# Hybrid block of state-space, mLSTM and product-key expert layers

A Trainium2 kernel in Tile, and a series of changes to it. Each change is traced through the code, then its result is given.

`front` computes the state-space branch, four mLSTM heads and their gates, and `peer` computes the product-key expert layer. Accurate fp32 products split each operand into `F32R` high and low parts, and `mm3` accumulates three matmuls in PSUM. In the head loop `weights` fills a `pm` tile with exponentials on ScalarE, VectorE multiplies the scores in, and TensorE sums the values. `peer`'s main loop walks 128 keys: it forms the gated weights `w`, splits `w` and `raw`, accumulates into `op_`, and gathers expert rows with `GP.indirect_dma_start` for the first 128 tokens. Tiles take slots of tagged pools at their first write, data edges are tracked automatically, and `inorder` also pins Vector instructions once `loop[0]` is set.

## The inputs

The reference program's inputs, by name, type and shape:

~~~text
x: float32 [1, 512, 1024]
meta_tokens: float32 [16, 1024]
norm1_g: float32 [1, 1024]
w_in: float32 [1, 1024, 4608]
ssm_a_re: float32 [1, 32, 64]
ssm_a_im: float32 [1, 32, 64]
ssm_log_dt: float32 [1, 32]
ssm_b_re: float32 [1, 32, 64, 16]
ssm_b_im: float32 [1, 32, 64, 16]
ssm_c_re: float32 [1, 32, 16, 64]
ssm_c_im: float32 [1, 32, 16, 64]
ssm_d: float32 [1, 512]
ssm_w_glu: float32 [1, 512, 512]
ssm_b_glu: float32 [1, 512]
w_ssm_out: float32 [1, 512, 1024]
ml_conv_w: float32 [1, 4, 1024]
ml_conv_b: float32 [1, 1024]
ml_wq: float32 [1, 256, 4, 4]
ml_wk: float32 [1, 256, 4, 4]
ml_wv: float32 [1, 256, 4, 4]
ml_w_if: float32 [1, 3072, 8]
ml_b_if: float32 [1, 8]
ml_norm_g: float32 [1, 1024]
ml_skip: float32 [1, 1024]
w_ml_out: float32 [1, 1024, 1024]
w_out: float32 [1, 1024, 1024]
norm2_g: float32 [1, 1024]
peer_w_q: float32 [1, 1024, 2048]
peer_sub_keys: float32 [1, 8, 2, 128, 128]
peer_u: float32 [1, 16384, 1024]
peer_v: float32 [1, 16384, 1024]
final_norm_g: float32 [1024]
~~~

## The kernel

This version passes the check below. Parts that the changes do not touch are left out, as marked.

~~~python
import math
from contextlib import ExitStack
import numpy as np
import concourse.bass as bass
import concourse.tile as tile
from concourse import mybir
from concourse.masks import make_identity
from concourse._compat import with_exitstack
F32 = mybir.dt.float32
F32R = mybir.dt.float32r
BF16 = mybir.dt.bfloat16
F16 = mybir.dt.float16
I32 = mybir.dt.int32
U32 = mybir.dt.uint32
AF = mybir.ActivationFunctionType
OP = mybir.AluOpType
AX = mybir.AxisListType
PSUM = bass.MemoryType.PSUM
DRAM = bass.MemoryType.DRAM
P = 128
D = 1024
NK = D // P
NM = 16
S = 512
T = NM + S
NT = S // P
EPS = 1e-6
G = 32
NP_ = G // 2
CH = 16
L = 8
NC_ = T // L
NCR = S // L
H = 4
DH = 256
PH = 8
NKEY = 128
TOPK = 16
NSEG = 2 * PH
NEG = -3.0e38
CNT = [TOPK // (a + 1) for a in range(TOPK)]
NCAND = sum(CNT)
TB = 32
PAR = (("g1", 8), ("a_re", 16), ("a_im", 16), ("log_dt", 16), ("b_glu", 4), ("conv_w", 32), ("conv_b", 8),
       ("mnorm_g", 8), ("skip", 8), ("ssm_d", 4), ("wqkv", 96), ("wk4", 128))
PARB = (("b_re", 256), ("b_im", 256), ("c_re", 256), ("c_im", 256))
TWO_PI = 2.0 * math.pi
MAGIC = 12582912.0
def f32(ap):
    return ap.bitcast(F32)
@with_exitstack
def tile_hybrid_block(ctx: ExitStack, tc: tile.TileContext, a: dict, out: bass.AP, dbg: dict | None = None):
    nc = tc.nc
    V, A, PE, GP, SY = nc.vector, nc.scalar, nc.tensor, nc.gpsimd, nc.sync
    def dump(name, ap):
        if dbg is not None and name in dbg:
            SY.dma_start(dbg[name], ap)
    cst = ctx.enter_context(tc.tile_pool(name="cst", bufs=1))
    dram = ctx.enter_context(tc.tile_pool(name="dram", bufs=1, space=DRAM))
    ident = cst.tile([P, P], F32, name="ident")
    make_identity(nc, ident)
    def split(hi, lo, src, eng=V):
        A.activation(hi, src, AF.Copy)
        return eng.tensor_tensor(lo, src, f32(hi), op=OP.subtract)
    def mm3(ps, lh, ll, rh, rl, first, last, pin=None):
        i_ = PE.matmul(ps, lh, rh, start=first, stop=False)
        if pin:
            pin(i_)
        PE.matmul(ps, lh, rl, start=False, stop=False)
        return PE.matmul(ps, ll, rh, start=False, stop=last)
    def rsqrt(o, e, t, p):
        i_ = V.tensor_scalar(o.bitcast(I32), e.bitcast(I32), -0.5, float(0x5f3759df), op0=OP.mult, op1=OP.add)
        V.tensor_tensor(t, o, o, op=OP.mult)
        V.tensor_tensor(t, t, e, op=OP.mult)
        V.tensor_scalar(p, t, 0.375, -1.25, op0=OP.mult, op1=OP.add)
        V.tensor_tensor(t, t, p, op=OP.mult)
        V.scalar_tensor_tensor(o, t, 1.875, o, op0=OP.add, op1=OP.mult)
        V.tensor_tensor(t, o, o, op=OP.mult)
        V.scalar_tensor_tensor(t, t, -0.5, e, op0=OP.mult, op1=OP.mult)
        return i_, V.scalar_tensor_tensor(o, t, 1.5, o, op0=OP.add, op1=OP.mult)
    def rsqrt_cols(pool, ms, n, tag, scale=1.0, more=None):
        e = pool.tile([P, n], F32, name=f"{tag}e", tag=f"{tag}e")
        if more is not None:
            V.scalar_tensor_tensor(e, ms, EPS, more, op0=OP.add, op1=OP.add)
        elif scale == 1.0:
            V.tensor_scalar(e, ms, EPS, None, op0=OP.add)
        else:
            V.tensor_scalar(e, ms, scale, EPS, op0=OP.mult, op1=OP.add)
        o = pool.tile([P, n], F32, name=f"{tag}o", tag=f"{tag}o")
        t = pool.tile([P, n], F32, name=f"{tag}t", tag=f"{tag}t")
        p = pool.tile([P, n], F32, name=f"{tag}p", tag=f"{tag}p")
        rsqrt(o, e, t, p)
        return o
    h2d = dram.tile([S, D], F32, name="h2d")
    gds = dram.tile([P // TB, P, NKEY, TB], F32, name="gds")
    x0 = cst.tile([P, D], F32, name="x0")
    qt01 = cst.tile([P, 2, S], F32, name="qt01")
    xnp = ctx.enter_context(tc.tile_pool(name="xnp", bufs=4))
    xh, xl, blanks = front(tc, a, dbg, cst, dram, xnp, ident, h2d, gds, x0, qt01, dump, split, mm3, rsqrt, rsqrt_cols)
    peer(tc, a, out, dbg, cst, dram, xh, xl, blanks, ident, h2d, gds, x0, qt01, dump, split, mm3, rsqrt_cols)
def front(tc, a, dbg, cst, dram, xnp, ident, h2d, gds, x0, qt01, dump, split, mm3, rsqrt, rsqrt_cols):
    nc = tc.nc
    V, A, PE, GP, SY = nc.vector, nc.scalar, nc.tensor, nc.gpsimd, nc.sync
    es = ExitStack()
    with es:
        lng = es.enter_context(tc.tile_pool(name="lng", bufs=1))
        wp = es.enter_context(tc.tile_pool(name="wp", bufs=2))
        sm = es.enter_context(tc.tile_pool(name="sm", bufs=1))
        ps = es.enter_context(tc.tile_pool(name="ps", bufs=4, space=PSUM))
        pt = es.enter_context(tc.tile_pool(name="pt", bufs=4, space=PSUM))
        phase = {}
        nblk = [0]
        NG = 20
        def half(name, slot, shape=(P, 4, T), dt=F32):
            pool = phase["pool"] if slot[0] == "p" else lng
            return pool.tile(list(shape), dt, tag=slot, name=name)
        def pmm(name, shape=(P, 512)):
            return ps.tile(list(shape), F32, tag="mm", name=name)
        def ptr(name, shape=(P, 512)):
            return pt.tile(list(shape), F32, tag="tr", name=name)
        def quart(name, shape=(P, 2, T), dt=F32):
            return phase["q"].tile(list(shape), dt, tag="q", name=name)
        def wblock(src, name, nk=NK):
            raw = wp.tile([P, NK, P], F32, tag="wraw", name=f"{name}_w", bufs=2)
            SY.dma_start(raw[:, :nk] if len(src.shape) == 3 else raw.rearrange("p (b k) n -> p b k n", b=2), src)
            hi = wp.tile([P, NK, P], F32R, tag="whi", name=f"{name}_h")
            lo = wp.tile([P, NK, P], F32R, tag="wlo", name=f"{name}_l")
            nblk[0] += 1
            i_ = split(hi[:, :nk], lo[:, :nk], raw[:, :nk], GP if nblk[0] == 2 or nblk[0] > NG + 8 or 12 < nblk[0] <= NG and nblk[0] % 2 else V)
            if nblk[0] > NG + 6 and blank:
                blanks.append(later(SY.dma_start(blank.pop(0), zero.unsqueeze(1).to_broadcast([P, 2, D])), i_))
            return hi, lo
        def later(ins, on):
            tc.add_manual_dep(ins.ins, on.ins.name, mybir.DependencyInfo(
                mybir.DependencyClass.Sync, mybir.DependencyReason.SCHED_ONLY), reason="order")
            return ins
        def small(name, shape, src=None, eng=None, dt=F32):
            t = sm.tile(list(shape), dt, name=name)
            if src is not None:
                (eng or GP).dma_start(t, src)
            return t
        def tt(o, x, y, op, eng=V):
            return eng.tensor_tensor(o, x, y, op=op)
# ... lines 144 to 156 left out
        par = sm.tile([P, sum(n for _, n in PAR)], F32, name="par")
# ... lines 158 to 171 left out
        phase["pool"] = p5.enter_context(tc.tile_pool(name="p5", bufs=1))
# ... lines 173 to 183 left out
        GP.affine_select(bmask, bmask, pattern=[[4, 32], [0, 4]], compare_op=OP.is_ge, fill=0.0, base=3,
                         channel_multiplier=-1)
        def blockdiag(o, w, b0, nb, eng=GP):
            sh = [P, nb, 32, 4]
            tt(o.rearrange("p b (n d) -> p b n d", d=4), w[:, b0:b0 + nb].unsqueeze(2).to_broadcast(sh),
               bmask.unsqueeze(1).to_broadcast(sh), OP.mult, eng)
# ... lines 190 to 193 left out
        xnh = [xnp.tile([P, 4, T], F32R, tag="xn", name=f"xnh{j}") for j in range(2)]
        xnl = [xnp.tile([P, 4, T], F32R, tag="xn", name=f"xnl{j}") for j in range(2)]
# ... lines 196 to 205 left out
        CT = [slice(max(i, 0), i + P) for i in range(NM - P, T, P)]
# ... lines 207 to 220 left out
        def sp(name, shape=(P, NP_)):
            return sm.tile(list(shape), F32, name=name)
# ... lines 223 to 238 left out
        PI_ = float(np.nextafter(np.float32(math.pi), np.float32(0)))
# ... lines 240 to 253 left out
        def cmul(o_r, o_i, x_r, x_i, y_r, y_i, t, eng=V):
            tt(o_r, x_r, y_r, OP.mult, eng)
            tt(t, x_i, y_i, OP.mult, eng)
            tt(o_r, o_r, t, OP.subtract, eng)
            tt(o_i, x_r, y_i, OP.mult, eng)
            tt(t, x_i, y_r, OP.mult, eng)
            tt(o_i, o_i, t, OP.add, eng)
# ... lines 261 to 284 left out
        def proj(hi, lo, ps_, rhs, nk=NK):
            for k in range(nk):
                rh, rl = rhs(k)
                i_ = PE.matmul(ps_, hi[:, k], rh, start=k == 0, stop=False)
                first = i_ if k == 0 else first
                PE.matmul(ps_, hi[:, k], rl, start=False, stop=False)
                PE.matmul(ps_, lo[:, k], rh, start=False, stop=k == nk - 1)
            return first
        ut = half("ut", "mix1", (P, 4, L, NC_))
        ud = dram.tile([G * CH, L, NC_], F32, name="ud")
# ... lines 295 to 342 left out
        def every(x):
            return x.unsqueeze(2).to_broadcast(sh) if x.shape[-1] == CH else x.unsqueeze(3).to_broadcast(sh)
# ... lines 345 to 347 left out
        outers = [x for o, a_, b_, c_, d_, op in outers for x in (
            (o, every(a_), every(b_), OP.mult), (t3, every(c_), every(d_), OP.mult), (o, o, t3, op))]
        def outer(on):
            for _ in range(2):
                later(tt(*outers.pop(0)), on)
        xmt, xct = [], []
        def xmproj(b):
# ... lines 355 to 364 left out
            return i_
        def conv(b, on):
            xm, xc = xmt[b // 4][:, b % 4], xct[b // 4][:, b % 4]
            for s_ in (1, 2, 3):
                later(V.scalar_tensor_tensor(xc[:, s_:], xm[:, :T - s_], convw[:, b, 3 - s_:4 - s_], xc[:, s_:],
                                             op0=OP.mult, op1=OP.add), on)
            sg = zero[:, :T]
            A.activation(sg, xc, AF.Sigmoid)
            tt(xc, xc, sg, OP.mult)
        l1 = [half(f"l1{x}", f"pB{x}", (P, NP_, P)) for x in "ri"]
        def l1part(x):
            for q in range(4):
                p = ptr(f"l1p{x}{q}", (P, 4, P))
                for k in range(4):
                    PE.transpose(p[:, k], w1[x][:, 4 * q + k].rearrange("p l c -> p (l c)"), ident)
                A.copy(l1[x][:, 4 * q:4 * q + 4], p)
# ... lines 381 to 392 left out
        def gkpart(q):
            for x in range(2):
                for r in range(4):
                    PE.matmul(gp_[32 * r:32 * r + 32, q], gkd[:, 2 + x, 4 * q + r].rearrange("p g c -> p (g c)"),
                              w1[x][:, 4 * q + r].rearrange("p l c -> p (l c)"), start=x == 0, stop=x == 1)
        mix = [half("mix0", "mix0", (P, 4, S))]
        def gsgate(b, w=None):
            hi, lo = w or wblock(a["w_in"][20 + b], f"wgs{b}")
            p = pmm(f"gs{b}")
            for k in range(NK):
                mm3(p, hi[:, k], lo[:, k], xnh[k // 4][:, k % 4, NM:], xnl[k // 4][:, k % 4, NM:], k == 0, k == NK - 1)
            o = mix[b // 4][:, b % 4]
            i_ = tt(o, p, nt[:, NM:], OP.mult)
            A.activation(o, o, AF.Sigmoid)
            return i_
# ... lines 408 to 428 left out
        def turn(o, v, sg):
            for x in range(2):
                tt(o[:, x], v[:, x], phs[0], OP.mult)
                tt(sct, v[:, 1 - x], phs[1], OP.mult)
                i_ = tt(o[:, x], o[:, x], sct, OP.add if (x == 0) == (sg < 0) else OP.subtract)
            return i_
# ... lines 435 to 467 left out
        for q in range(2):
# ... lines 469 to 474 left out
            for i in range(8):
                for x in range(2):
                    for r in range(2):
                        m = slice(64 * r, 64 * r + 64)
                        PE.matmul(yps[r][:, i], l3[x][m, 8 * q + i].rearrange("p l c -> p (l c)"),
                                  st[m, x, 8 * q + i, 1:NC_ - 1], start=False, stop=i == 7 and x == 1)
            for r in range(2):
                A.copy(ys[:, 16 * q:16 * q + 16].rearrange("p (i r) n -> p r i n", r=2)[:, r], yps[r])
        mix.append(half("mix1", "mix1", (P, 4, S)))
        gsgate(4)
        wg56 = [wblock(a["w_in"][20 + b], f"wgs{b}") for b in (5, 6)]
        yd = dram.tile([L, G, CH, NCR], F32, name="yd")
        yt = half("yt", "pBi", (P, 4, L, NCR))
        for t_ in range(L):
            SY.dma_start(yd[t_].rearrange("g c n -> c g n"), ys[t_ * CH:(t_ + 1) * CH])
        for t_ in range(L):
            SY.dma_start(yt[:, :, t_], yd[t_].rearrange("(q g) c n -> (g c) q n", q=4))
# ... lines 492 to 495 left out
        gp = [ptr(f"gate{h}", (P, 264)) for h in range(2)]
        for k in range(0, 16, 4):
            xk = (xct if k < 8 else xmt)[k % 8 // 4]
            for h in range(2):
                for r in range(4):
                    i_ = PE.matmul(gp[h][32 * r:32 * r + 32], wgt[:, k + r], xk[:, r, h * 264:(h + 1) * 264],
                                   start=k == 0, stop=k == 12)
                    if r:
                        tc.keep_in_program_order(i_)
        gsum = rwf[:, 3]
        for h in range(2):
            A.activation(gsum[:, h * 264:(h + 1) * 264], gp[h], AF.Identity, bias=bif)
        lip = [ptr(f"lip{h}", (H, 264)) for h in range(2)]
        rwb = half("rwb", "pE")
# ... lines 510 to 513 left out
        XC = [0, P, 2 * P, 3 * P, T - P]
# ... lines 515 to 539 left out
        ST = [0] + [NM + i * P for i in range(NT)] + [T]
# ... lines 541 to 546 left out
        dump("mr", mr)
        tt(li, li, fl, OP.subtract)
        mud = dram.tile([H, S], F32, name="mud")
        em = z_
        tt(amu, fl, mr, OP.subtract)
        SY.dma_start(mud, amu[:, NM:])
        A.activation(em, mr, AF.Exp, scale=-1.0)
        dv = small("dv", (H, NT + 1))
        V.memset(dv, 0.0)
        for b in range(5, NK):
            gsgate(b, wg56.pop(0) if wg56 else None)
        dump("ys_pre", yt)
        yg = half("yg", "pCr", (P, 4, S))
        A.activation(yg, yt.rearrange("p q l n -> p q (l n)"), AF.Gelu_apprx_tanh)
        ygh, ygl = half("ygh", "pCi", (P, 4, S), F32R), half("ygl", "pD0", (P, 4, S), F32R)
        for q in range(4):
            split(ygh[:, q], ygl[:, q], yg[:, q])
        y2h, y2l = half("y2h", "pD1", (P, 4, S), F32R), half("y2l", "pAi", (P, 4, S), F32R)
        for b in range(4):
# ... lines 566 to 569 left out
            proj(hi, lo, p, lambda k: [ygh[:, k], ygl[:, k]], 4)
            sg = half(f"sglu{b}", ("pBr", "pBi")[b % 2], (P, S))
            A.activation(sg, p, AF.Sigmoid, bias=bglu[:, b:b + 1])
            tt(yg[:, b], yg[:, b], sg, OP.mult)
            lo_ = split(y2h[:, b], y2l[:, b], yg[:, b])
        dump("ys_glu", yg)
        for b in range(NK):
# ... lines 577 to 583 left out
        def zproducts(h):
            ps_ = [(ptr, pmm)[i // 2](f"z{h}{i}", (P, DH)) for i in range(NT)]
            for kk in range(2):
                hi, lo = (x.rearrange("p (k c) n -> p k (c n)", c=2) for x in wblock(
                    a["w_z"][h, kk].rearrange("p k (c n) -> p (k c) n", c=2), f"wz{h}{kk}"))
                for i in range(NT):
                    c = slice(NM + i * P, NM + (i + 1) * P)
                    for k in range(4):
                        mm3(ps_[i], xnh[kk][:, k, c], xnl[kk][:, k, c], hi[:, k], lo[:, k],
                            kk == 0 and k == 0, kk == 1 and k == 3)
            return ps_
        zps = {0: zproducts(0)}
        cb = small("cb", (P, 20, H))
        cbp = ptr("cbp", (P, 20, H))
        def slot(j, i):
            return i * (i + 1) // 2 + j
        crs = half("crs", "pAi")[:H]
# ... lines 601 to 616 left out
        phase["pool"] = pm_.enter_context(tc.tile_pool(name="pmh", bufs=2, reuse_waits="tile"))
        phase["q"] = pm_.enter_context(tc.tile_pool(name="pmq", bufs=12, reuse_waits="tile"))
        zs_ = {}
        def zgate(h):
            ps_ = zps.pop(h) if h in zps else zproducts(h)
            zs_[h] = quart(f"zs{h}", (P, NT, DH))
            for i in range(NT):
                A.activation(zs_[h][:, i], ps_[i], AF.Sigmoid, scale=root[:, i + 1:i + 2])
        qk_, v_ = {}, {}
        def queries(h):
            bd = phase["q"].tile([P, 2, P], F32, tag="bd", name=f"bdq{h}", bufs=2)
            blockdiag(bd, wqk, 2 * h, 2)
            qt = quart(f"qt{h}")
            for kk in range(2):
                b = 2 * h + kk
                p = pmm(f"q{h}{kk}")
                PE.matmul(p, bd[:, kk], xct[b // 4][:, b % 4, NM:], start=True, stop=True)
                A.copy(qt[:, kk, NM:], p)
            qk_[h] = qt
        def values(h):
            bd = phase["q"].tile([P, 2, P], F32, tag="bd", name=f"bdv{h}", bufs=2)
            blockdiag(bd, wqkv[:, 2], 2 * h, 2)
            vt = quart(f"vt{h}", (P, NT, DH + 1))
            vm = phase["q"].tile([P, DH + 1], F32, tag="vm", name=f"vm{h}", bufs=H)
# ... lines 641 to 662 left out
        cmask = small("cmask", (P, P))
        GP.memset(cmask, 0.0)
        GP.affine_select(cmask, cmask, pattern=[[1, P]], compare_op=OP.is_ge, fill=-1.0e30, base=0,
                         channel_multiplier=-1)
        gm = [half(f"gm{j}", f"xmt{j}", (P, 4, S)) for j in range(2)]
        def gmgate(b, on=None):
            hi, lo = wblock(a["w_in"][28 + b], f"wgm{b}")
            p = (pmm, ptr)[b % 2](f"gm{b}")
            first = proj(hi, lo, p, lambda k: [x[k // 4][:, k % 4, NM:] for x in (xnh, xnl)])
            if on is not None:
                later(first, on)
            o = gm[b // 4][:, b % 4]
            tt(o, p, nt[:, NM:], OP.mult)
            A.activation(o, o, AF.Sigmoid)
        OFF = [0, 512, 896, 1152]
        pms, squares = {}, []
        def weights(h):
            mup = phase["q"].tile([P, S], F32, tag="mu", name=f"mu{h}", bufs=2)
            SY.dma_start(mup, mud[h:h + 1].to_broadcast([P, S]))
            pm = half(f"pm{h}", "pm", (P, 1408))
            for i in range(NT):
                mu = mup[:, i * P:(i + 1) * P]
                m = slice(32 * i, 32 * i + NM)
                turn_ = [A.activation(pm[m, 1280:], mu[m], AF.Exp, bias=cb[m, 10, h:h + 1])]
                for j in range(i + 1):
                    o = pm[:, OFF[j] + (i - j) * P:OFF[j] + (i - j + 1) * P]
                    if i == j:
                        tt(o, mu, cmask, OP.add)
                    turn_.append(A.activation(o, o if i == j else mu, AF.Exp, bias=cb[:, slot(j, i), h:h + 1]))
                for i_ in turn_ if h > 1 else ():
                    later(i_, squares[h - 2])
            pms[h] = pm
        weights(0)
        for h in range(H):
            if h + 1 < H:
                zgate(h + 1)
                queries(h + 1)
                gmgate(2 * h)
            zs, qt, vt, vm, pm = zs_[h], qk_[h], *v_[h], pms[h]
            xk = [xct[(2 * h + kk) // 4][:, (2 * h + kk) % 4] for kk in range(2)]
            p = ptr(f"sm{h}", (P, P))
# ... lines 704 to 707 left out
            for i in range(NT):
                o = pm[32 * i:32 * i + NM, 1280:]
                V.scalar_tensor_tensor(o, p[32 * i:32 * i + NM], DH ** -0.5, o, op0=OP.mult, op1=OP.mult)
            for j in range(NT):
                c0, w, o0 = NM + j * P, S - j * P, OFF[j]
                p = pmm(f"s{h}{j}")
                for kk in range(2):
                    PE.matmul(p[:, :w], xk[kk][:, c0:c0 + P], qt[:, kk, T - w:], start=kk == 0, stop=kk == 1)
                V.scalar_tensor_tensor(pm[:, o0:o0 + w], p[:, :w], DH ** -0.5, pm[:, o0:o0 + w],
                                       op0=OP.mult, op1=OP.mult)
            hs = quart(f"hs{h}", (P, NT, DH))
            dn = sm.tile([P, NT], F32, tag="dn", name=f"dn{h}", bufs=2)
            nps = []
            for i in range(NT):
                p = pmm(f"n{h}{i}", (P, DH + 1))
                for j in range(i + 1):
                    PE.matmul(p, pm[:, OFF[j] + (i - j) * P:OFF[j] + (i - j + 1) * P], vt[:, j], start=j == 0, stop=False)
                nps.append(p)
            for i in range(NT):
                m = slice(32 * i, 32 * i + NM)
                lastn = tc.keep_in_program_order(PE.matmul(nps[i], pm[m, 1280:], vm[m], start=False, stop=True))
            for i in range(NT):
                A.activation(dn[:, i:i + 1], nps[i][:, DH:], AF.Abs)
            if h + 1 == H:
                gmgate(2 * h, lastn)
            gmgate(2 * h + 1, lastn)
            tt(dn, dn, cb[:, 14:18, h], OP.max)
            V.reciprocal(dn, dn)
            hss = sm.tile([P, NT], F32, tag="hss", name=f"hss{h}", bufs=2)
            for i in range(NT):
                V.scalar_tensor_tensor(hs[:, i], nps[i][:, :DH], dn[:, i:i + 1], zs[:, i], op0=OP.mult, op1=OP.mult)
                squares[h:] = [A.activation(zs[:, i], hs[:, i], AF.Square, scale=DH ** -0.5, accum_out=hss[:, i:i + 1])]
            if h + 1 < H:
                weights(h + 1)
            rs = rsqrt_cols(sm, hss, NT, "hn")
            for i in range(NT):
                V.tensor_scalar(hs[:, i], hs[:, i], rs[:, i:i + 1], None, op0=OP.mult)
            for kk in range(2):
                b = 2 * h + kk
                p = ptr(f"ht{h}{kk}", (P, NT, P))
                for i in range(NT):
                    PE.transpose(p[:, i], hs[:, i, kk * P:(kk + 1) * P], ident)
                xc = xct[b // 4][:, b % 4, NM:]
                V.tensor_scalar(xc, xc, msk[:, b:b + 1], None, op0=OP.mult)
# ... lines 752 to 755 left out
        phase["pool"] = es.enter_context(tc.tile_pool(name="pe", bufs=1, reuse_waits="tile"))
        ymh = [half(f"ymh{j}", f"pA{j}", (P, 4, S), F32R) for j in range(2)]
        yml = [half(f"yml{j}", f"pB{j}", (P, 4, S), F32R) for j in range(2)]
        for b in range(NK):
            split(ymh[b // 4][:, b % 4], yml[b // 4][:, b % 4], xct[b // 4][:, b % 4, NM:])
        mxh = [half(f"mxh{j}", f"pC{j}", (P, 4, S), F32R) for j in range(2)]
        mxl = [half(f"mxl{j}", f"pD{j}", (P, 4, S), F32R) for j in range(2)]
# ... lines 763 to 773 left out
        def wout(c, slots):
            got = []
            for n in range(2):
                th = half(f"woh{c}{n}", slots[2 * n], (P, 4, 512), F32R)
                tl = half(f"wol{c}{n}", slots[2 * n + 1], (P, 4, 512), F32R)
                for m in range(2):
                    raw = wp.tile([P, 2, 512], F32, tag="wraw", name=f"wo{c}{n}{m}", bufs=2)
                    SY.dma_start(raw, a["w_out"][c, 2 * n + m])
                    split(th[:, 2 * m:2 * m + 2], tl[:, 2 * m:2 * m + 2], raw, V)
                got += [(th[:, k], tl[:, k]) for k in range(4)]
            return got
# ... lines 785 to 792 left out
        for c, slots in ((0, ("xct0", "xct1", "mix0", "xmt0")), (1, ("pA0", "pA1", "pB0", "pB1"))):
            wo = wout(c, slots)
            if c == 1:
                g2 = wp.tile([P, D], F32, tag="wraw", name="g2", bufs=2)
                A.dma_start(g2, a["g2"].to_broadcast([P, D]))
                xh = [xnp.tile([P, 4, S], F32R, tag="xn", name=f"x2h{j}") for j in range(2)]
                xl = [xnp.tile([P, 4, S], F32R, tag="xn", name=f"x2l{j}") for j in range(2)]
                wq = [wblock(a["w_q"][s_], f"wq{s_}") for s_ in range(2)]
                qp = []
            for i in range(NT):
# ... lines 803 to 808 left out
                if c == 0:
                    ss2.append(sm.tile([P, 2], F32, name=f"ss2{i}"))
# ... lines 811 to 833 left out
def peer(tc, a, out, dbg, cst, dram, xh, xl, blanks, ident, h2d, gds, x0, qt01, dump, split, mm3, rsqrt_cols):
    nc = tc.nc
    V, A, PE, GP, SY = nc.vector, nc.scalar, nc.tensor, nc.gpsimd, nc.sync
    NTD = NT - 1
    SD = NTD * P
    JB = 8
    RA = 6
    NSP = 80
    SP_ = [j for j in range(NKEY) if j * NSP // NKEY != (j - 1) * NSP // NKEY]
    NEARLY = 25
    LEFT = 10
    LAST = 3
    GS = 32768.0
    def tt(o, x, y, op, eng=V):
        eng.tensor_tensor(o, x, y, op=op)
    es = ExitStack()
    with es:
        pool = es.enter_context(tc.tile_pool(name="pp", bufs=1, reuse_waits="tile"))
        up = es.enter_context(tc.tile_pool(name="up", bufs=2, reuse_waits="tile"))
        hps = es.enter_context(tc.tile_pool(name="hps", bufs=2, space=PSUM))
        gd = dram.tile([2 * P // TB, P, NKEY, TB], F32, name="gd")
        ad = dram.tile([len(SP_), P, SD], F32, name="ad")
        acts = {}
        loop = [False]
        def inorder(ins):
            if loop[0]:
                tc.keep_in_program_order(ins)
            return ins
        clock = [0.0]
        def load(j, eng):
            raw = up.tile([P, NK, P], F32, tag="uraw", name=f"u{j}", bufs=3)
            SY.dma_start(raw, a["ut"][j])
            hi = up.tile([P, NK, P], F32R, tag="uhi", name=f"uh{j}", bufs=3)
            lo = up.tile([P, NK, P], F32R, tag="ulo", name=f"ul{j}", bufs=3)
            inorder(split(hi, lo, raw, eng))
            return hi, lo
        def hidden(j, k0=0, k1=NK, eng=V):
            if k0 == 0:
                acts[j] = *load(j, eng), hps.tile([P, SD], F32, tag="h", name=f"h{j}")
            hi, lo, p = acts[j]
            clock[0] += (k1 - k0) * 0.52
            for k in range(k0, k1):
                mm3(p, hi[:, k], lo[:, k], xh[k // 4][:, k % 4, P:], xl[k // 4][:, k % 4, P:], k == 0, k == NK - 1)
            if k1 == NK:
                acts[j] = up.tile([P, SD], F32, tag="act", name=f"act{j}", bufs=RA + 3)
                A.activation(acts[j], p, AF.Gelu_apprx_tanh)
                if j in SP_:
                    SY.dma_start(ad[SP_.index(j)], acts.pop(j))
        e0 = pool.tile([P, P], I32, name="e0")
        w0 = pool.tile([P, P], F32, name="w0")
        hsl = pool.tile([P, P], F32, name="hsl")
        pace = []
        rows = {}
        def after(ins, on):
            if on is not None:
                tc.add_manual_dep(ins.ins, on.ins.name, mybir.DependencyInfo(
                    mybir.DependencyClass.Sync, mybir.DependencyReason.SCHED_ONLY), reason="pace of the gathers")
        def fetch(s_, t):
            rows[s_], c = t, s_ % P
            return GP.indirect_dma_start(out=t, out_offset=None, in_=a["u"] if s_ < P else a["v"],
                                         in_offset=bass.IndirectOffsetOnAxis(ap=e0[:, c:c + 1], axis=0))
        def use(s_, jk):
            g, c = rows.pop(s_), s_ % P
            if s_ < P:
                i_ = V.scalar_tensor_tensor(jk, g, 1.0, x0, op0=OP.mult, op1=OP.mult, accum_out=hsl[:, c:c + 1])
                if s_ == P - 1:
                    inorder(i_)
                    A.activation(hsl, hsl, AF.Gelu_apprx_tanh)
                    i_ = V.tensor_tensor(w0, w0, hsl, op=OP.mult)
            elif c == 0:
                i_ = V.tensor_scalar(ac0, g, w0[:, 0:1], None, op0=OP.mult)
            else:
                i_ = V.scalar_tensor_tensor(ac0, g, w0[:, c:c + 1], ac0, op0=OP.mult, op1=OP.add)
            return i_
        rp = ExitStack()
        rm = rp.enter_context(tc.tile_pool(name="rm", bufs=1, reuse_waits="tile"))
        mp = rp.enter_context(tc.tile_pool(name="mp", bufs=2, space=PSUM))
        pw = rp.enter_context(tc.tile_pool(name="pw", bufs=2, reuse_waits="tile"))
        rq = ExitStack()
        rw = rq.enter_context(tc.tile_pool(name="rq", bufs=2, reuse_waits="tile"))
        sv = [rm.tile([P, PH, 2, TOPK], F32, name=f"sv{i}") for i in range(NT)]
        si = [rm.tile([P, PH, 2, TOPK], U32, name=f"si{i}") for i in range(NT)]
        iot = rm.tile([P, P], F32, name="iot")
        GP.iota(iot, pattern=[[1, P]], base=0, channel_multiplier=0, allow_small_or_imprecise_dtypes=True)
        iob = rm.tile([P, P, 2], F16, name="iob")
        V.tensor_copy(iob, iot.unsqueeze(2).to_broadcast([P, P, 2]))
        cpi = rm.tile([P, 2], I32, name="cpi")
# ... lines 921 to 923 left out
        cpf = rm.tile([P, 2], F32, name="cpf")
        V.tensor_copy(cpf, cpi)
        tt(cpf[:, 0:1], cpf[:, 0:1], cpf[:, 1:2], OP.add)
        rk = rm.tile([P, 3, TOPK, PH], F16, name="rk")
# ... lines 928 to 938 left out
        def top16(vals, idx, src, tmp):
            V.max(vals[:, 0:8], src)
            V.max_index(idx[:, 0:8], vals[:, 0:8], src)
            V.match_replace(tmp, in_to_replace=vals[:, 0:8], in_values=src, imm_value=NEG)
            V.max(vals[:, 8:16], tmp)
            V.max_index(idx[:, 8:16], vals[:, 8:16], tmp)
        keys = rw.tile([P, NSEG, P], F32, name="keys", bufs=1)
        SY.dma_start(keys, a["keys"])
        lows = []
        def scores(s_):
            if s_ < 2:
                qt = qt01[:, s_]
            else:
                raw = rw.tile([P, NK, P], F32, tag="qraw", name=f"wq{s_}")
                SY.dma_start(raw, a["w_q"][s_])
                hi = rw.tile([P, NK, P], F32R, tag="qhi", name=f"wqh{s_}")
                lo = rw.tile([P, NK, P], F32R, tag="qlo", name=f"wql{s_}")
                lows.append(split(hi, lo, raw, GP))
                p = mp.tile([P, S], F32, tag="mm", name=f"q{s_}")
                for k in range(NK):
                    mm3(p, hi[:, k], lo[:, k], xh[k // 4][:, k % 4], xl[k // 4][:, k % 4], k == 0, k == NK - 1)
                qt = rw.tile([P, S], F32, tag="qt", name=f"qt{s_}")
                A.copy(qt, p)
            sc = mp.tile([P, NT, P], F32, tag="sc", name=f"sc{s_}")
            for i in range(NT):
                PE.matmul(sc[:, i], qt[:, i * P:(i + 1) * P], keys[:, s_], start=True, stop=True)
            for i in ((1, 0, 2, 3) if s_ % 2 else range(NT)):
                tmp = rw.tile([P, P], F32, tag="tk", name=f"tk{s_}{i}")
                top16(sv[i][:, s_ // 2, s_ % 2], si[i][:, s_ // 2, s_ % 2], sc[:, i], tmp)
        prs = {}
        def pairs_of(i, h0=0, h1=PH):
            nh, hs, n_ = h1 - h0, slice(h0, h1), f"{i}{h0}"
            if h0 == 0:
                prs[i] = [pw.tile([P, PH, TOPK], F32, tag=t, name=f"{t}{i}") for t in ("cs", "ef")]
                prs[i].append(pool.tile([P, P], F32, name="gw1") if i == 1 else w0 if i == 0 else
                              pw.tile([P, P], F32, tag="gw", name=f"gw{i}"))
                if i == 1:
                    prs[i].append(pool.tile([P, P], I32, name="ix1"))
            cs, ef = (x[:, hs] for x in prs[i][:2])
            w = prs[i][2].rearrange("p (h k) -> p h k", h=PH)[:, hs]
            cand = pw.tile([P, nh, NCAND], F32, tag="cand", name=f"cand{n_}", bufs=1)
# ... lines 980 to 991 left out
            ky, d = (pw.tile([P, 2, TOPK, nh], F16, tag=t, name=f"{t}{n_}", bufs=1) for t in ("rky", "rkd"))
# ... lines 993 to 996 left out
            ci = pw.tile([P, nh, TOPK], U32, tag="ci", name=f"ci{n_}", bufs=1)
            for h in range(nh):
                tmp = pw.tile([P, NCAND], F32, tag="tkc", name=f"tkc{n_}{h}", bufs=1)
# ... lines 1000 to 1002 left out
            cf, cb = (pw.tile([P, TOPK, nh], F16, tag=t, name=f"{t}{n_}", bufs=1) for t in ("cf", "cb"))
            V.tensor_copy(cf, ci.rearrange("p h k -> p k h"))
            ge = pw.tile(sh, F16, tag="ge", name=f"ge{n_}", bufs=1)
            m = pw.tile([P, 3] + sh[1:], F16, tag="m", name=f"m{n_}", bufs=1)
            def each(x):
                return x[:, :, :nh].unsqueeze(2).to_broadcast(sh)
            def total(x):
                r = TOPK // 2
                while r:
                    tt(x[:, :, :r], x[:, :, :r], x[:, :, r:2 * r], OP.add)
                    r //= 2
# ... lines 1014 to 1029 left out
            sm_ = pw.tile([P, nh], F32, tag="sm_", name=f"sm_{n_}")
# ... lines 1031 to 1040 left out
        RB = 5
        NE = 7
        LAG = 24.0
        early = dict(t=8.0, columns=0, due=[], got=0, used=0, jk=None, last=None)
        def pinned(ins):
            before = [i for i in nc.cur_bb.bb.instructions[-600:] if i.engine == ins.ins.engine and i is not ins.ins]
            for i in before[-40:]:
                tc.add_manual_dep(ins.ins, i.name, mybir.DependencyInfo(
                    mybir.DependencyClass.NoSync, mybir.DependencyReason.DATA), reason="order")
        def beside(flush=False):
            e = early
            while True:
# ... lines 1053 to 1060 left out
                if e["jk"] and e["columns"] % TOPK == 0 and e["got"] < NEARLY and e["got"] * TOPK < (e["columns"] - 3 * TOPK) * RB:
                    if e["got"] - e["used"] + RB > NE:
                        break
                    for n in range(e["got"], e["got"] + RB):
                        k = n % NE
                        if k < 4:
                            r = up.tile([P, D], F32, tag="vraw", name=f"ge{n}", bufs=4)
                        else:
                            r = rw.tile([P, D], F32, tag=f"early{k}", name=f"ge{n}", bufs=1)
# ... lines 1070 to 1078 left out
        def scatter(n):
            early["columns"] += len(cols[:n])
            for ix, wt, c in cols[:n]:
# ... lines 1082 to 1093 left out
                if early["last"]:
                    tc.add_manual_dep(i_.ins, early["last"].ins.name, mybir.DependencyInfo(
# ... lines 1096 to 1098 left out
        def behind(ins, on):
            tc.add_manual_dep(ins.ins, on.ins.name, mybir.DependencyInfo(
                mybir.DependencyClass.Sync, mybir.DependencyReason.DATA), reason="gates added up")
        def gates(i, others):
            ef, w = prs[i][1].rearrange("p h k -> p (h k)"), prs[i][2]
            p = mp.tile([P, 2, P], F32, tag="tr", name=f"et{i}")
            PE.transpose(p[:, 0], ef, ident)
            PE.transpose(p[:, 1], w, ident)
            ei = rw.tile([P, 2, P], I32, tag="ei", name=f"ei{i}", bufs=1)
# ... lines 1108 to 1110 left out
            eb = rw.tile([P, 2, P], F16, tag="eb", name=f"eb{i}", bufs=1)
            V.tensor_copy(eb, ei)
            wt = rw.tile([P, 2, P], F32, tag="wt", name=f"wt{i}", bufs=1)
            wb = rw.tile([P, 2, P], F16, tag="wb", name=f"wb{i}", bufs=1)
# ... lines 1115 to 1120 left out
            def each(x):
                return x.rearrange("p (a t) -> p a t", t=2).unsqueeze(2).to_broadcast(sh)
            for b in range(P // TB):
                stg = rw.tile([P, NKEY, TB], F32, tag="stg", name=f"stg{i}{b}")
                for q in range(TB // 8):
                    c = slice(b * TB + q * 8, b * TB + q * 8 + 8)
                    o1 = rw.tile(sh, F16, tag="o1", name=f"o1{i}{b}{q}")
                    o2 = rw.tile(sh, F16, tag="o2", name=f"o2{i}{b}{q}")
                    ow = rw.tile([P, 2] + sh[1:], F16, tag="ow", name=f"ow{i}{b}{q}")
# ... lines 1130 to 1133 left out
                    for h in range(2):
                        p = mp.tile([P, 4, P], F32, tag=("mm", "sc", "tr")[(2 * q + h) % 3], name=f"gp{i}{b}{q}{h}")
# ... lines 1136 to 1146 left out
        def ready(j):
            if j in SP_:
                acts[j] = up.tile([P, SD], F32, tag="act", name=f"acl{j}", bufs=RA + 3)
                SY.dma_start(acts[j], ad[SP_.index(j)])
            else:
                hidden(j)
# ... lines 1153 to 1157 left out
        def fill(us):
            done[0] += us
            if paced[0]:
                beside()
            while todo and (ntodo - len(todo)) * whole < done[0] * ntodo:
                j, h = todo.pop(0)
                hidden(j, 2 * h, 2 * h + 2)
        def filled(*of):
            for us in pairs_of(*of):
                fill(us)
                yield
        def beside_gates():
            yield from filled(3)
# ... lines 1171 to 1178 left out
        rw = rp.enter_context(tc.tile_pool(name="rw", bufs=2, reuse_waits="tile"))
        paced[0] = True
        for of in ((1, PH // 2, PH), (0,), (2,)):
            for _ in filled(*of):
                pass
            if of == (0,):
                V.tensor_copy(e0, prs[0][1].rearrange("p h k -> p (h k)"))
                early["jk"] = rw.tile([P, D], BF16, name="jke", bufs=1)
# ... lines 1187 to 1189 left out
        for j, h in todo + [(j, h) for j in SP_[-LEFT:] for h in range(4)]:
            hidden(j, 2 * h, 2 * h + 2)
            beside()
        beside(True)
        for j in range(RA):
            ready(j)
        rp.close()
        vp = es.enter_context(tc.tile_pool(name="vp", bufs=2, reuse_waits="tile"))
        acc = es.enter_context(tc.tile_pool(name="acc", bufs=1, space=PSUM))
        op_ = [acc.tile([P, D], F32, name=f"o{i}") for i in range(NTD)]
        ac0 = vp.tile([P, D], F32, name="ac0", bufs=1)
        ops = []
        def products(i, j, wh, wl, vh, vl, pin=None, halves=(0, 1)):
            s_ = slice(i * P, (i + 1) * P)
            for c in halves:
                cc = slice(c * 512, (c + 1) * 512)
                last = mm3(op_[i][:, cc], wh[:, s_], wl[:, s_], vh[:, cc], vl[:, cc], j == 0, j == NKEY - 1, pin)
            return last
        due = 0
        loop[0] = True
        for j in range(NKEY):
            if j + RA < NKEY:
                ready(j + RA)
            if j % JB == 0:
                gin = vp.tile([P, SD // TB, JB, TB], F32, tag="gin", name=f"gi{j}")
                nb = P // TB
                i_ = SY.dma_start(gin[:, :nb], gds[:, :, j:j + JB].rearrange("b i j t -> i b j t"))
                for o in heads[-1]:
                    behind(i_, o)
                tc.keep_in_program_order(i_)
                SY.dma_start(gin[:, nb:], gd[:, :, j:j + JB].rearrange("b i j t -> i b j t"))
            w = vp.tile([P, SD], F32, tag="w", name=f"w{j}", bufs=3)
            raw = up.tile([P, D], F32, tag="vraw", name=f"v{j}", bufs=4)
            SY.dma_start(raw, a["v"][j * P:(j + 1) * P])
            inorder(V.tensor_tensor(w.rearrange("p (b t) -> p b t", t=TB), gin[:, :, j % JB],
                                    acts.pop(j).rearrange("p (b t) -> p b t", t=TB), op=OP.mult))
            wh = vp.tile([P, SD], F32R, tag="wh", name=f"wh{j}", bufs=3)
            wl = vp.tile([P, SD], F32R, tag="wl", name=f"wl{j}", bufs=3)
            A.activation(wh, w, AF.Copy)
            vh = vp.tile([P, D], F32R, tag="vhi", name=f"vh{j}", bufs=3)
            vl = vp.tile([P, D], F32R, tag="vlo", name=f"vl{j}", bufs=3)
            inorder(split(vh, vl, raw))
            upto = min(j + 1, NKEY - 6) * (2 * P - NEARLY) // (NKEY - 6)
            for last in (0, 1):
                while due < (upto if last else min(due + 1, upto)):
                    n = NEARLY + due
                    due += 1
                    fetch(n, vp.tile([P, D], F32, tag="gt", name=f"g{n}", bufs=7))
                    inorder(use(n, vp.tile([P, D], BF16, tag="jk", name=f"jk{n}", bufs=1)))
                    if not last:
                        break
                if not last:
                    inorder(V.tensor_tensor(wl, w, f32(wh), op=OP.subtract))
            ops.append((j, wh, wl, vh, vl))
            if j < NKEY - LAST:
                for i in range(NTD):
                    last = products(i, *ops[j])
                pace.append(last)
            elif j == NKEY - 1:
                for i in range(NTD):
                    for c in range(2):
                        for n in range(NKEY - LAST, NKEY):
                            products(i, *ops[n], tc.keep_in_program_order if i or c else None, (c,))
        fin = es.enter_context(tc.tile_pool(name="fin", bufs=1, reuse_waits="tile"))
        gf = qt01.rearrange("p a s -> p (a s)")
        after(SY.dma_start(gf, a["gf"].to_broadcast([P, D])), pace[NKEY - 8])
        hr = [up.tile([P, NK, P], F32, tag=("uraw", "uraw", "uraw", "ulo")[i], name=f"hr{i}", bufs=3)
              .rearrange("p k n -> p (k n)") for i in range(NT)]
        for i in range(NT):
            after(SY.dma_start(hr[i], h2d[i * P:(i + 1) * P]), pace[NKEY - 6 + i // 2])
        sq = [up.tile([P, D], F32, tag="vraw", name=f"sq3{i}", bufs=4) for i in range(NT)]
        cc = [slice(c * 512, (c + 1) * 512) for c in range(2)]
        jq = fin.tile([P, D // 2], BF16, name="jq")
        def order(i_):
            return inorder(i_)
        for i in range(NT):
            ss = fin.tile([P, 2], F32, name=f"ss3{i}")
            y, x = hr[i], op_[i - 1] if i else ac0
            for c in range(2):
                order(V.tensor_tensor(y[:, cc[c]], x[:, cc[c]], y[:, cc[c]], op=OP.add))
                A.activation(jq, y[:, cc[c]], AF.Square, scale=1.0 / math.sqrt(D), accum_out=ss[:, c:c + 1])
                order(V.tensor_tensor(sq[i][:, cc[c]], y[:, cc[c]], gf[:, cc[c]], op=OP.mult))
            rstd = rsqrt_cols(fin, ss[:, 0:1], 1, f"n3{i}", more=ss[:, 1:2])
# ... lines 1273 to 1282 left out
    def blocks(w):
        k, n = w.shape
        return c(w.reshape(k // P, P, n // P, P).transpose(2, 1, 0, 3))
    def cols(v):
        return c(v.reshape(-1, P).T)
    def pairs(v):
        return c(v.reshape(NP_, 2, 64, -1).transpose(1, 2, 0, 3).reshape(P, NP_, -1))
# ... lines 1290 to 1322 left out
def kernel(**inputs):
    import concourse.bacc as bacc
    from concourse.bass_utils import run_bass_kernel_spmd
    nc = bacc.Bacc("TRN2", target_bir_lowering=False, num_devices=1)
    arrays = {f"in_{k}": v for k, v in prepare(inputs).items()}
    aps = {k[3:]: nc.dram_tensor(k, v.shape, mybir.dt.from_np(v.dtype), kind="ExternalInput").ap()
           for k, v in arrays.items()}
    out = nc.dram_tensor("out", (S, D), F32, kind="ExternalOutput").ap()
    with tile.TileContext(nc, schedule_with_timeline_sim=True) as tc:
        tile_hybrid_block(tc, aps, out)
    r = run_bass_kernel_spmd(nc, [arrays], core_ids=[0])
    return r.results[0]["out"].reshape(1, S, D)
~~~

## The check

Each version is built for the chip and then run in the instruction-level simulator with its race detector on. The run must end, and the outputs must be finite and agree with the reference within bounds. A version can fail by a data race (a PSUM bank conflict among them), a semaphore race, a deadlock, NaN or inf, wrong values, a read of memory that it has not written, or a refusal by the build. The simulator fills memory that was never written with NaN and refuses most reads of bytes that still belong to an earlier tile. Tile gives a tile its slot at its first write; tiles of one tag take their slots in the order in which the code first writes them, while other ready work may be reordered; a deadlock over slots is found when the kernel is built.

## Change 1, to the kernel above

~~~diff
--- before.py
+++ after.py
@@ -486,9 +486,9 @@
         yd = dram.tile([L, G, CH, NCR], F32, name="yd")
         yt = half("yt", "pBi", (P, 4, L, NCR))
         for t_ in range(L):
-            SY.dma_start(yd[t_].rearrange("g c n -> c g n"), ys[t_ * CH:(t_ + 1) * CH])
+            (SY, A)[t_ % 2].dma_start(yd[t_].rearrange("g c n -> c g n"), ys[t_ * CH:(t_ + 1) * CH])
         for t_ in range(L):
-            SY.dma_start(yt[:, :, t_], yd[t_].rearrange("(q g) c n -> (g c) q n", q=4))
+            (SY, A)[t_ % 2].dma_start(yt[:, :, t_], yd[t_].rearrange("(q g) c n -> (g c) q n", q=4))
         rwf = half("rwa", "pF")
         rwa = rwf[:H]
         li, xf, e_, y_ = (rwa[:, n] for n in range(4))
@@ -675,7 +675,7 @@
             tt(o, p, nt[:, NM:], OP.mult)
             A.activation(o, o, AF.Sigmoid)
         OFF = [0, 512, 896, 1152]
-        pms, squares = {}, []
+        pms = {}
         def weights(h):
             mup = phase["q"].tile([P, S], F32, tag="mu", name=f"mu{h}", bufs=2)
             SY.dma_start(mup, mud[h:h + 1].to_broadcast([P, S]))
@@ -683,14 +683,12 @@
             for i in range(NT):
                 mu = mup[:, i * P:(i + 1) * P]
                 m = slice(32 * i, 32 * i + NM)
-                turn_ = [A.activation(pm[m, 1280:], mu[m], AF.Exp, bias=cb[m, 10, h:h + 1])]
+                A.activation(pm[m, 1280:], mu[m], AF.Exp, bias=cb[m, 10, h:h + 1])
                 for j in range(i + 1):
                     o = pm[:, OFF[j] + (i - j) * P:OFF[j] + (i - j + 1) * P]
                     if i == j:
                         tt(o, mu, cmask, OP.add)
-                    turn_.append(A.activation(o, o if i == j else mu, AF.Exp, bias=cb[:, slot(j, i), h:h + 1]))
-                for i_ in turn_ if h > 1 else ():
-                    later(i_, squares[h - 2])
+                    A.activation(o, o if i == j else mu, AF.Exp, bias=cb[:, slot(j, i), h:h + 1])
             pms[h] = pm
         weights(0)
         for h in range(H):
@@ -736,7 +734,7 @@
             hss = sm.tile([P, NT], F32, tag="hss", name=f"hss{h}", bufs=2)
             for i in range(NT):
                 V.scalar_tensor_tensor(hs[:, i], nps[i][:, :DH], dn[:, i:i + 1], zs[:, i], op0=OP.mult, op1=OP.mult)
-                squares[h:] = [A.activation(zs[:, i], hs[:, i], AF.Square, scale=DH ** -0.5, accum_out=hss[:, i:i + 1])]
+                A.activation(zs[:, i], hs[:, i], AF.Square, scale=DH ** -0.5, accum_out=hss[:, i:i + 1])
             if h + 1 < H:
                 weights(h + 1)
             rs = rsqrt_cols(sm, hss, NT, "hn")
@@ -1221,25 +1219,14 @@
             w = vp.tile([P, SD], F32, tag="w", name=f"w{j}", bufs=3)
             raw = up.tile([P, D], F32, tag="vraw", name=f"v{j}", bufs=4)
             SY.dma_start(raw, a["v"][j * P:(j + 1) * P])
+            vh = vp.tile([P, D], F32R, tag="vhi", name=f"vh{j}", bufs=3)
+            vl = vp.tile([P, D], F32R, tag="vlo", name=f"vl{j}", bufs=3)
+            inorder(split(vh, vl, raw))
             inorder(V.tensor_tensor(w.rearrange("p (b t) -> p b t", t=TB), gin[:, :, j % JB],
                                     acts.pop(j).rearrange("p (b t) -> p b t", t=TB), op=OP.mult))
             wh = vp.tile([P, SD], F32R, tag="wh", name=f"wh{j}", bufs=3)
             wl = vp.tile([P, SD], F32R, tag="wl", name=f"wl{j}", bufs=3)
-            A.activation(wh, w, AF.Copy)
-            vh = vp.tile([P, D], F32R, tag="vhi", name=f"vh{j}", bufs=3)
-            vl = vp.tile([P, D], F32R, tag="vlo", name=f"vl{j}", bufs=3)
-            inorder(split(vh, vl, raw))
-            upto = min(j + 1, NKEY - 6) * (2 * P - NEARLY) // (NKEY - 6)
-            for last in (0, 1):
-                while due < (upto if last else min(due + 1, upto)):
-                    n = NEARLY + due
-                    due += 1
-                    fetch(n, vp.tile([P, D], F32, tag="gt", name=f"g{n}", bufs=7))
-                    inorder(use(n, vp.tile([P, D], BF16, tag="jk", name=f"jk{n}", bufs=1)))
-                    if not last:
-                        break
-                if not last:
-                    inorder(V.tensor_tensor(wl, w, f32(wh), op=OP.subtract))
+            inorder(split(wh, wl, w))
             ops.append((j, wh, wl, vh, vl))
             if j < NKEY - LAST:
                 for i in range(NTD):
@@ -1250,6 +1237,11 @@
                     for c in range(2):
                         for n in range(NKEY - LAST, NKEY):
                             products(i, *ops[n], tc.keep_in_program_order if i or c else None, (c,))
+            while due < min(j + 1, NKEY - 6) * (2 * P - NEARLY) // (NKEY - 6):
+                n = NEARLY + due
+                due += 1
+                fetch(n, vp.tile([P, D], F32, tag="gt", name=f"g{n}", bufs=7))
+                inorder(use(n, vp.tile([P, D], BF16, tag="jk", name=f"jk{n}", bufs=1)))
         fin = es.enter_context(tc.tile_pool(name="fin", bufs=1, reuse_waits="tile"))
         gf = qt01.rearrange("p a s -> p (a s)")
         after(SY.dma_start(gf, a["gf"].to_broadcast([P, D])), pace[NKEY - 8])
~~~

The change alternates the `yd` and `yt` transfers between two queues, drops the edges from `squares` to the `weights` exponentials, and in `peer`'s loop moves the `vh`/`vl` split first and the gathers last. Two things are to be checked: whether the pinned Vector order can always advance with the slots of `wh`, `wl`, `vh`, `vl` and `gt`, and whether every `yt` read waits for the `yd` writes it needs.

In `peer`'s loop an iteration pins `load`'s split where `ready` calls `hidden`, the `vl` subtraction, the `w` product, the `wl` subtraction, then each `use`. `wh`, `wl`, `vh` and `vl` have `bufs=3`. Up to `j = 124` the `products` reading them are issued in the same iteration, and `LAST = 3` keeps the tiles of 125, 126 and 127 alive, exactly three. `gt` has seven slots, and each `fetch` is followed by its `use`. At `s_ == P - 1`, `inorder(i_)` is called before the `w0` product is issued. Every slot wait and pin points at earlier code, so the earliest pending instruction can always run.

Read `t_` touches only `yd[t_]`, which write `t_` fills, for `L = 8` pairs. The Trainium skill ("DMA: Bandwidth & Descriptors") states that a shared queue does not order two DMAs; the full completion count does. `yd` is a `dram.tile`, so that edge is tracked and waited on from either queue. The dropped `squares` edges carried no data: squares touch `hs`, `zs`, `hss`, the exponentials `mup`, `cb`, `pm`.

Verdict: it passes the check.

Result: the version passed the check.

## Change 2, to the kernel above

~~~diff
--- before.py
+++ after.py
@@ -683,14 +683,12 @@
             for i in range(NT):
                 mu = mup[:, i * P:(i + 1) * P]
                 m = slice(32 * i, 32 * i + NM)
-                turn_ = [A.activation(pm[m, 1280:], mu[m], AF.Exp, bias=cb[m, 10, h:h + 1])]
+                A.activation(pm[m, 1280:], mu[m], AF.Exp, bias=cb[m, 10, h:h + 1])
                 for j in range(i + 1):
                     o = pm[:, OFF[j] + (i - j) * P:OFF[j] + (i - j + 1) * P]
                     if i == j:
                         tt(o, mu, cmask, OP.add)
-                    turn_.append(A.activation(o, o if i == j else mu, AF.Exp, bias=cb[:, slot(j, i), h:h + 1]))
-                for i_ in turn_ if h > 1 else ():
-                    later(i_, squares[h - 2])
+                    A.activation(o, o if i == j else mu, AF.Exp, bias=cb[:, slot(j, i), h:h + 1])
             pms[h] = pm
         weights(0)
         for h in range(H):
~~~

The change removes the scheduling edges that held the exponentials of `weights(h)` for `h > 1` behind the last square of head `h - 2`. Two things are to be checked: whether the order the Activation engine is then given leaves no cycle over the slots of `pm` and `mu`, and whether each write into a reused `pm` slot waits for the last matmul reading `pms[h - 2]`.

`half(f"pm{h}", "pm", (P, 1408))` draws on pool `pmh` with `bufs=2`, and the `mu` tag has two slots as well. `weights(0)` stands before the loop and `weights(h + 1)` in iteration `h`, so `pms[2]` needs the slot of `pms[0]` and `pms[3]` that of `pms[1]`. Those are used up in iterations 0 and 1, earlier in the code, and a `mu` tile is read only inside its own `weights` call. The removed edges joined exponentials, which touch `mup`, `cb` and `pm`, to squares, which touch `hs`, `zs` and `hss`. Removing them adds no wait, and the slot waits of `pm` and `mu` all point backwards, so no cycle forms over these slots.

Head `h - 2` ends its use of `pm` with `PE.matmul(nps[i], pm[m, 1280:], vm[m], start=False, stop=True)` at `i = 3`. In the code the first write for head `h` is the exponential into `pm[m, 1280:]` at `i = 0`. A slot is released only after every accessor of its old tile, so this write, or the Vector add if that is placed first, waits for those matmuls without `squares`, and the later writes go into the tile already granted.

Verdict: it passes the check.

Result: the version passed the check.

## Change 3, on top of change 1

~~~diff
--- before.py
+++ after.py
@@ -695,6 +695,7 @@
             if h + 1 < H:
                 zgate(h + 1)
                 queries(h + 1)
+                weights(h + 1)
                 gmgate(2 * h)
             zs, qt, vt, vm, pm = zs_[h], qk_[h], *v_[h], pms[h]
             xk = [xct[(2 * h + kk) // 4][:, (2 * h + kk) % 4] for kk in range(2)]
@@ -735,8 +736,6 @@
             for i in range(NT):
                 V.scalar_tensor_tensor(hs[:, i], nps[i][:, :DH], dn[:, i:i + 1], zs[:, i], op0=OP.mult, op1=OP.mult)
                 A.activation(zs[:, i], hs[:, i], AF.Square, scale=DH ** -0.5, accum_out=hss[:, i:i + 1])
-            if h + 1 < H:
-                weights(h + 1)
             rs = rsqrt_cols(sm, hss, NT, "hn")
             for i in range(NT):
                 V.tensor_scalar(hs[:, i], hs[:, i], rs[:, i:i + 1], None, op0=OP.mult)
~~~

The change calls `weights(h + 1)` near the start of head `h`'s iteration, before `gmgate(2 * h)`, instead of after that head's squares. Two things are to be checked: whether the two `pm` slots suffice when `pms[h + 1]` is written before the matmuls read `pms[h]`, and whether the earlier Activation and Vector work leaves the engines an order free of deadlock.

The `pm` tag has `bufs=2` in pool `pmh`. `weights(0)` before the loop takes one slot and iteration 0 fills the other with `pms[1]`. Iteration 1 writes `pms[2]` into the slot of `pms[0]`, whose last matmul, `lastn`, was issued in iteration 0. Iteration 2 writes `pms[3]` over `pms[1]` in the same way, and iteration 3 calls no `weights`. So only `pms[h]` and `pms[h + 1]` are alive together, two tiles for two slots, and the name `pm` is still bound to `pms[h]` for the score products and matmuls.

One `weights` call issues Activation exponentials and four Vector adds, `tt(o, mu, cmask, OP.add)`. They read `cb`, `cmask` and `mup`, which is loaded from `mud`; `weights(0)` reads the same sources before the loop. The `mu` tag has two slots, each tile is read only within its own call, and no PSUM or `q` slot is taken. The edge `later(first, on)` still points at `lastn`, issued before that `gmgate`. Data edges, the slot waits of `pm` and `mu`, this edge and the pins on the last matmuls all lead to earlier code, so the moved `weights` call adds no cycle.

Verdict: it passes the check.

Result: the version passed the check.

## Change 4, on top of change 1

~~~diff
--- before.py
+++ after.py
@@ -895,9 +895,8 @@
             if s_ < P:
                 i_ = V.scalar_tensor_tensor(jk, g, 1.0, x0, op0=OP.mult, op1=OP.mult, accum_out=hsl[:, c:c + 1])
                 if s_ == P - 1:
-                    inorder(i_)
                     A.activation(hsl, hsl, AF.Gelu_apprx_tanh)
-                    i_ = V.tensor_tensor(w0, w0, hsl, op=OP.mult)
+                    tt(w0, w0, hsl, OP.mult)
             elif c == 0:
                 i_ = V.tensor_scalar(ac0, g, w0[:, 0:1], None, op0=OP.mult)
             else:
@@ -1204,7 +1203,6 @@
                 last = mm3(op_[i][:, cc], wh[:, s_], wl[:, s_], vh[:, cc], vl[:, cc], j == 0, j == NKEY - 1, pin)
             return last
         due = 0
-        loop[0] = True
         for j in range(NKEY):
             if j + RA < NKEY:
                 ready(j + RA)
~~~

The change stops setting `loop[0]`, so `inorder` pins nothing in `peer`, and issues the product of `w0` and `hsl` through `tt` without keeping its instruction. Two things are to be checked: whether the unpinned Vector work can always obtain the slots of `w`, `wh`, `wl`, `vh`, `vl`, `gt` and `jk`, and whether the `w0` product stays between the Gelu of `hsl` and the first use of `w0` for `ac0`.

`inorder` returns its argument untouched while `loop[0]` is false, so the loop's Vector work is bound by data and slots alone. `w`, `wh`, `wl`, `vh` and `vl` have three slots. Up to `j = 124` the readers of an iteration's tiles stand in that iteration, and `LAST = 3` keeps the operand tiles of 125, 126 and 127 alive, exactly three. `gt` has seven slots with each `use` right behind its `fetch`. `jk` has one, touched by at most one instruction per tile. Tiles of a tag are first written in code order, so no later tile takes an earlier one's slot, and the earliest pending instruction can always run.

At `s_ == P - 1` the reduction writes `hsl[:, c:c + 1]`, the Gelu rewrites `hsl`, and the product reads `hsl` and rewrites `w0`. The next `use` reads `w0[:, 0:1]` for `ac0`. Shared bytes chain all four, and dependencies are recorded at issue, so no returned handle is needed. The Trainium skill ("VectorE: DVE Perf Modes") says such a same-engine scalar read can be stale when no semaphore stands between two consecutive instructions; the tracked edge supplies one.

Verdict: it passes the check.

Result: the version passed the check.

## Change 5, on top of change 4

~~~diff
--- before.py
+++ after.py
@@ -1203,6 +1203,7 @@
                 last = mm3(op_[i][:, cc], wh[:, s_], wl[:, s_], vh[:, cc], vl[:, cc], j == 0, j == NKEY - 1, pin)
             return last
         due = 0
+        loop[0] = True
         for j in range(NKEY):
             if j + RA < NKEY:
                 ready(j + RA)
~~~

The change sets `loop[0]` again before `peer`'s main loop, so `inorder` pins Vector instructions there, while `use` still returns the `hsl` reduction rather than the `w0` product. Two things are to be checked: whether pinning that reduction after `tt(w0, w0, hsl, OP.mult)` has been issued leaves an order without a cycle, and whether the unpinned `w0` product completes before `ac0` is formed from `w0`.

`due` follows `min(j + 1, NKEY - 6) * (2 * P - NEARLY) // (NKEY - 6)`: 54 * 231 // 122 is 102 and 55 * 231 // 122 is 104. So the gather with `s_ == P - 1`, `NEARLY + 102`, falls in iteration `j = 54`. There `use` issues the `hsl` reduction, the Gelu and `tt(w0, w0, hsl, OP.mult)`, and returns the reduction. Only then does `inorder` call `tc.keep_in_program_order` on it, which places it behind the product, already issued on Vector by then. The product needs the Gelu, the Gelu needs the reduction's column, and the reduction now waits for the product. The circle is closed.

Vector instructions pinned afterwards wait behind it. The unread row and the next six fill the seven `gt` slots. The `vl` subtraction of `j = 55` never runs, so three `vhi` and four `vraw` slots stay held. The `gin` tile covering `j = 55` is never released, its successor takes the second slot, and the following load waits forever.

For `ac0`, a data edge does put the product before `V.tensor_scalar(ac0, ...)`, but neither instruction is ever reached.

Verdict: it deadlocks.

Result: the version deadlocked.

~~~text
DeadlockException: Deadlock detected!
Tile gi64_13523 (needed by I-13525, InstDMACopy from kernel.py::1217) is waiting for a slot of tag 'gin' of pool 'vp' (bufs=2); all of that tag's slots are held by gi48_12631, gi56_13081.
Tile u70_13490 (needed by I-13491, InstDMACopy from kernel.py::863) is waiting for a slot of tag 'uraw' of pool 'up' (bufs=3); all of that tag's slots are held by u62_13048, u65_13208, u67_13327.
Tile g134_13196 (needed by I-13199, InstDMACopy from kernel.py::891) is waiting for a slot of tag 'gt' of pool 'vp' (bufs=7); all of that tag's slots are held by g127_12990, g128_12998, g129_13036, g130_13042, g131_13114, g132_13152, g133_13158.
[cut]
~~~
